# Early norm0 statistics ahead of the modulation products, with a reworked Norm schedule and redistributed modulation copies

A Trainium2 kernel in raw Bass, reviewed for correctness before it was run.

## The reference

~~~python
import jax, jax.numpy as jnp
from jax import lax
import numpy as np
D_MODEL = 1024
BATCH = 1
SEQ = 1024
DEPTH = 1
CTX_LEN = 256
GRID_W = 64
N_MOD = 9
EPS = 1e-6
D_FF = 2816
ATTN_HEADS = 8
ATTN_KV_HEADS = 2
HEAD_DIM = 64
ROPE_AXIS_DIM = HEAD_DIM // 2
ROPE_THETA = 10000.0
BLOCK_Q = 128
GLA_HEADS = 4
GLA_DK = 64
GLA_DV = 128
GLA_RANK = 16
GLA_GATE_NORM = 16.0
GLA_CHUNK = 64
ATTN_Q_W = ATTN_HEADS * HEAD_DIM
ATTN_KV_W = ATTN_KV_HEADS * HEAD_DIM
GLA_K_W = GLA_HEADS * GLA_DK
GLA_V_W = GLA_HEADS * GLA_DV
N_BRANCH = 2
IN_SIZES = (ATTN_Q_W, ATTN_KV_W, ATTN_KV_W, GLA_K_W, GLA_K_W, GLA_V_W, GLA_V_W, 2 * GLA_RANK, N_BRANCH * D_MODEL)
IN_SPLITS = tuple(int(v) for v in np.cumsum(IN_SIZES)[:-1])
IN_WIDTH = int(sum(IN_SIZES))
kernel_name = "hybrid_gqa_gla_macaron_dit_layer"
def rms_norm(x, g):
    xf = x.astype(jnp.float32)
    y = xf * lax.rsqrt(jnp.mean(xf * xf, axis=-1, keepdims=True) + EPS)
    return y.astype(x.dtype) * g
def modulate(n, shift, scale):
    return n * (1 + scale) + shift
def swiglu(n, w_up, w_down):
    a, b = jnp.split(n @ w_up, 2, axis=-1)
    return (jax.nn.silu(a) * b) @ w_down
def half_ffn(h, mod, i, g, w_up, w_down):
    shift, scale, gate = mod[..., 3 * i, :], mod[..., 3 * i + 1, :], mod[..., 3 * i + 2, :]
    return h + 0.5 * gate * swiglu(modulate(rms_norm(h, g), shift, scale), w_up, w_down)
def axial_rope(T):
    rows = T // GRID_W
    row = jnp.repeat(jnp.arange(rows, dtype=jnp.float32), GRID_W)
    col = jnp.tile(jnp.arange(GRID_W, dtype=jnp.float32), rows)
    freqs = ROPE_THETA ** (-jnp.arange(0, ROPE_AXIS_DIM, 2, dtype=jnp.float32) / ROPE_AXIS_DIM)
    ang = jnp.concatenate([row[:, None] * freqs, col[:, None] * freqs], axis=-1)
    return jnp.cos(ang)[:, None, :], jnp.sin(ang)[:, None, :]
def apply_rope(x, cos, sin):
    xf = x.astype(jnp.float32)
    x1, x2 = xf[..., :HEAD_DIM // 2], xf[..., HEAD_DIM // 2:]
    return jnp.concatenate([x1 * cos - x2 * sin, x1 * sin + x2 * cos], axis=-1).astype(x.dtype)
def attn_heads(part, n_heads, g):
    return rms_norm(part.reshape(*part.shape[:-1], n_heads, HEAD_DIM), g)
def block_attention(q, k, v):
    B, T, Hq, hd = q.shape
    Hkv = k.shape[2]
    G = Hq // Hkv
    nblk = T // BLOCK_Q
    qb = q.reshape(B, nblk, BLOCK_Q, Hkv, G, hd).transpose(1, 0, 3, 4, 2, 5)
    kt = k.transpose(0, 2, 1, 3)
    vt = v.transpose(0, 2, 1, 3)
    scale = hd ** -0.5
    def one_block(qi):
        s = jnp.einsum('bkgqd,bksd->bkgqs', qi, kt).astype(jnp.float32) * scale
        p = jax.nn.softmax(s, axis=-1).astype(vt.dtype)
        return jnp.einsum('bkgqs,bksd->bkgqd', p, vt)
    o = lax.map(one_block, qb)
    return o.transpose(1, 0, 4, 2, 3, 5).reshape(B, T, Hq * hd)
def to_heads(a, n_heads):
    B, T, _ = a.shape
    return a.reshape(B, T, n_heads, -1).transpose(0, 2, 1, 3)
def gla_chunked(q, k, v, log_a, s0):
    dtype = v.dtype
    q, k, v, log_a = (a.astype(jnp.float32) for a in (q, k, v, log_a))
    B, H, T, dk = q.shape
    dv = v.shape[-1]
    n = T // GLA_CHUNK
    def to_chunks(a):
        return jnp.moveaxis(a.reshape(B, H, n, GLA_CHUNK, a.shape[-1]), 2, 0)
    idx = jnp.arange(GLA_CHUNK)
    lower = (idx[:, None] >= idx[None, :])[:, :, None]
    def step(s, inp):
        qi, ki, vi, gi = inp
        b = jnp.cumsum(gi, axis=2)
        o_inter = jnp.einsum('bhcd,bhde->bhce', qi * jnp.exp(b), s)
        diff = b[:, :, :, None, :] - b[:, :, None, :, :]
        decay = jnp.exp(jnp.where(lower, diff, -jnp.inf))
        A = jnp.einsum('bhid,bhjd,bhijd->bhij', qi, ki, decay)
        o_intra = jnp.einsum('bhij,bhje->bhie', A, vi)
        b_last = b[:, :, -1, :]
        s_new = jnp.exp(b_last)[..., None] * s + jnp.einsum(
            'bhcd,bhce->bhde', ki * jnp.exp(b_last[:, :, None, :] - b), vi)
        return s_new, o_inter + o_intra
    s_fin, o = lax.scan(step, s0, (to_chunks(q), to_chunks(k), to_chunks(v), to_chunks(log_a)))
    o = jnp.moveaxis(o, 0, 2).reshape(B, H, T, dv)
    return o.astype(dtype), s_fin
def gla_bidirectional(parts, w_dec, b_dec, s0_f, s0_b):
    gq = to_heads(parts[3], GLA_HEADS) * (GLA_DK ** -0.5)
    gk = to_heads(parts[4], GLA_HEADS)
    gv = to_heads(parts[5], GLA_HEADS)
    low_f, low_b = jnp.split(parts[7], 2, axis=-1)
    la_f = to_heads(jax.nn.log_sigmoid((low_f @ w_dec[0] + b_dec[0]).astype(jnp.float32)) / GLA_GATE_NORM, GLA_HEADS)
    la_b = to_heads(jax.nn.log_sigmoid((low_b @ w_dec[1] + b_dec[1]).astype(jnp.float32)) / GLA_GATE_NORM, GLA_HEADS)
    o_f, s_f = gla_chunked(gq, gk, gv, la_f, s0_f)
    flip = lambda a: jnp.flip(a, axis=2)
    o_b, s_b = gla_chunked(flip(gq), flip(gk), flip(gv), flip(la_b), s0_b)
    return o_f + flip(o_b), s_f, s_b
def merge_branches(parts, attn_o, gla_o, g_gla, w_branch, b_gate, w_out):
    B, H, T, _ = gla_o.shape
    gla_o = rms_norm(gla_o.transpose(0, 2, 1, 3), g_gla).reshape(B, T, GLA_V_W) * jax.nn.silu(parts[6])
    y_attn = attn_o @ w_branch[0]
    y_gla = gla_o @ w_branch[1]
    g_attn, g_gla_b = jnp.split(jax.nn.sigmoid(parts[8] + b_gate), 2, axis=-1)
    return (g_attn * y_attn + g_gla_b * y_gla) @ w_out
def setup_inputs(seed: int = 0) -> dict:
    key = jax.random.key(seed)
    ks = jax.random.split(key, 19)
    def nrm(k, shape, scale):
        return jax.random.normal(k, shape, jnp.float32) * scale
    D = D_MODEL
    return {
        "x": nrm(ks[0], (BATCH, SEQ, D), 1.0),
        "c": nrm(ks[1], (BATCH, D), 1.0),
        "ctx": nrm(ks[2], (BATCH, CTX_LEN, D), 1.0),
        "c_ctx": nrm(ks[3], (D,), 1.0),
        "w_mod": nrm(ks[4], (DEPTH, D, N_MOD * D), 0.5 * D ** -0.5),
        "b_mod": nrm(ks[5], (DEPTH, N_MOD * D), 0.02),
        "g_norm": 1.0 + nrm(ks[6], (DEPTH, 3, D), 0.02),
        "w_ffn_up": nrm(ks[7], (DEPTH, 2, D, 2 * D_FF), D ** -0.5),
        "w_ffn_down": nrm(ks[8], (DEPTH, 2, D_FF, D), D_FF ** -0.5),
        "w_in": nrm(ks[9], (DEPTH, D, IN_WIDTH), D ** -0.5),
        "g_q": 1.0 + nrm(ks[10], (DEPTH, HEAD_DIM), 0.02),
        "g_k": 1.0 + nrm(ks[11], (DEPTH, HEAD_DIM), 0.02),
        "w_decay": nrm(ks[12], (DEPTH, 2, GLA_RANK, GLA_K_W), GLA_RANK ** -0.5),
        "b_decay": nrm(ks[13], (DEPTH, 2, GLA_K_W), 0.1),
        "g_gla": 1.0 + nrm(ks[14], (DEPTH, GLA_DV), 0.02),
        "w_branch": nrm(ks[15], (DEPTH, N_BRANCH, ATTN_Q_W, D), ATTN_Q_W ** -0.5),
        "b_gate": nrm(ks[16], (DEPTH, N_BRANCH * D), 0.1),
        "w_out": nrm(ks[17], (DEPTH, D, D), D ** -0.5),
        "g_final": 1.0 + nrm(ks[18], (D,), 0.02),
    }
def reference(x, c, ctx, c_ctx, w_mod, b_mod, g_norm, w_ffn_up, w_ffn_down, w_in, g_q, g_k,
              w_decay, b_decay, g_gla, w_branch, b_gate, w_out, g_final):
    B, T, _ = x.shape
    cos, sin = axial_rope(T)
    s_zero = jnp.zeros((B, GLA_HEADS, GLA_DK, GLA_DV), jnp.float32)
    h, hc = x, ctx
    for l in range(DEPTH):
        last = l == DEPTH - 1
        m_lat = (jax.nn.silu(c) @ w_mod[l] + b_mod[l]).reshape(B, 1, N_MOD, D_MODEL)
        m_ctx = (jax.nn.silu(c_ctx) @ w_mod[l] + b_mod[l]).reshape(N_MOD, D_MODEL)
        h = half_ffn(h, m_lat, 0, g_norm[l, 0], w_ffn_up[l, 0], w_ffn_down[l, 0])
        hc = half_ffn(hc, m_ctx, 0, g_norm[l, 0], w_ffn_up[l, 0], w_ffn_down[l, 0])
        n_lat = modulate(rms_norm(h, g_norm[l, 1]), m_lat[..., 3, :], m_lat[..., 4, :])
        n_ctx = modulate(rms_norm(hc, g_norm[l, 1]), m_ctx[3], m_ctx[4])
        p_lat = jnp.split(n_lat @ w_in[l], IN_SPLITS, axis=-1)
        p_ctx = jnp.split(n_ctx @ w_in[l], IN_SPLITS, axis=-1)
        k_ctx = attn_heads(p_ctx[1], ATTN_KV_HEADS, g_k[l])
        v_ctx = p_ctx[2].reshape(*p_ctx[2].shape[:-1], ATTN_KV_HEADS, HEAD_DIM)
        q_lat = apply_rope(attn_heads(p_lat[0], ATTN_HEADS, g_q[l]), cos, sin)
        k_lat = apply_rope(attn_heads(p_lat[1], ATTN_KV_HEADS, g_k[l]), cos, sin)
        v_lat = p_lat[2].reshape(B, T, ATTN_KV_HEADS, HEAD_DIM)
        attn_lat = block_attention(q_lat, jnp.concatenate([k_lat, k_ctx], axis=1),
                                   jnp.concatenate([v_lat, v_ctx], axis=1))
        gla_ctx, s_f, s_b = gla_bidirectional(p_ctx, w_decay[l], b_decay[l], s_zero, s_zero)
        gla_lat, _, _ = gla_bidirectional(p_lat, w_decay[l], b_decay[l], s_f, s_b)
        h = h + m_lat[..., 5, :] * merge_branches(p_lat, attn_lat, gla_lat, g_gla[l], w_branch[l], b_gate[l], w_out[l])
        if not last:
            q_ctx = attn_heads(p_ctx[0], ATTN_HEADS, g_q[l])
            attn_ctx = block_attention(q_ctx, k_ctx, v_ctx)
            hc = hc + m_ctx[5] * merge_branches(p_ctx, attn_ctx, gla_ctx, g_gla[l], w_branch[l], b_gate[l], w_out[l])
            hc = half_ffn(hc, m_ctx, 2, g_norm[l, 2], w_ffn_up[l, 1], w_ffn_down[l, 1])
        h = half_ffn(h, m_lat, 2, g_norm[l, 2], w_ffn_up[l, 1], w_ffn_down[l, 1])
    return rms_norm(h, g_final)
_drawn_inputs = setup_inputs
def setup_inputs(seed=0):
    import zlib
    import numpy as np
    out = dict(_drawn_inputs(seed))
    spreads = {}
    factors = {'ctx': 5.422,
     'c_ctx': 4.585,
     'b_mod': 3.422,
     'g_norm': 8.0,
     'g_q': 8.0,
     'g_k': 8.0,
     'w_decay': 2.808,
     'b_decay': 8.0,
     'g_gla': 8.0,
     'b_gate': 8.0,
     'g_final': 2.904}
    for name, (base, spread) in spreads.items():
        noise = np.random.default_rng([zlib.crc32(name.encode()), seed]).standard_normal(out[name].shape)
        drawn = base * np.exp(spread * noise) if base else spread * noise
        out[name] = __import__('jax').numpy.asarray(drawn.astype(out[name].dtype))
    for name, factor in factors.items():
        out[name] = (out[name] * factor).astype(out[name].dtype)
    return out
~~~

## The kernel before

This version passed the check below.

Parts that the change does not touch are left out, as marked.

~~~python
from contextlib import ExitStack
import concourse.bass as bass
from concourse import mybir
import numpy as np
F32 = mybir.dt.float32
F32R = mybir.dt.float32r
I32 = mybir.dt.int32
ALU = mybir.AluOpType
ACT = mybir.ActivationFunctionType
AX_X = mybir.AxisListType.X
P = 128
D = 1024
KT = D // P
SEQ = 1024
CTX = 256
TOK = SEQ + CTX
D_FF = 2816
EPS = 1e-6
HEADS, KV_HEADS, HD = 8, 2, 64
GLA_HEADS, DK, DV = 4, 64, 128
RANK = 16
GATE_NORM = 16.0
GRID_W = 64
ROPE_THETA = 10000.0
SCALE = HD ** -0.5
LAT = [(0, 512), (512, 512)]
ALL = LAT + [(1024, 256)]
C_Q, C_K, C_V = 0, 512, 640
C_GQ, C_GK, C_GV, C_GZ, C_LOW, C_GATE = 768, 1024, 1280, 1792, 2304, 2336
A_BMOD, A_GNORM, A_GFINAL, A_BGATE, A_C = 0, 72, 96, 104, 120
B_CCTX, B_BDEC, B_GGLA, B_GQ, B_GK = 0, 8, 12, 13, 14
B_ROWS = 15
N_LEVELS = 7
K_ID, K_ONES, K_BLK, K_PERM, K_MASK = 0, 1, 2, 3, 4
N_CONST = K_MASK + N_LEVELS
PANEL0 = 2
CHUNK = 128
N_CHUNKS = TOK // CHUNK
LAT_CHUNKS = SEQ // CHUNK
def shape_constants():
# ... lines 41 to 43 left out
    c[:, K_ONES] = 1
    c[:, K_BLK] = (i[:, None] // HD == i[None, :] // HD)
    c[i, K_PERM, i ^ (HD // 2)] = 1
    for n in range(N_LEVELS):
        half = CHUNK >> (n + 1)
        same = i[:, None] // (2 * half) == i[None, :] // (2 * half)
        other = (i[:, None] // half) != (i[None, :] // half)
        c[:, K_MASK + n] = same & other
    return c.reshape(P, N_CONST * P)
def rope_tables():
# ... lines 54 to 56 left out
    row, col = (t // GRID_W).astype(np.float32), (t % GRID_W).astype(np.float32)
    ang = np.concatenate([row[:, None] * freqs, col[:, None] * freqs], axis=-1).astype(np.float32)
    d = np.arange(P)
    sign = np.where(d % HD < HD // 2, -1, 1).astype(np.float32)
    cos, sin = np.cos(ang).T, np.sin(ang).T
    return np.stack([cos[d % axis], sin[d % axis] * sign[:, None]]).astype(np.float32)
def build(nc, x, c, ctx_in, c_ctx, w_mod, b_mod, g_norm, w_ffn_up, w_ffn_down, w_in, g_q, g_k,
          w_decay, b_decay, g_gla, w_branch, b_gate, w_out, g_final, consts, rope, out):
# ... lines 65 to 68 left out
    def sem(name):
        return stack.enter_context(nc.semaphore(name))
# ... lines 71 to 81 left out
    prod = at("prod", 170, [2, 512])
    sq = at("sq", 174, [2, 512])
    rstd = at("rstd", 178, [TOK])
    cols_a, cols_b = at("cols_a", 183, [P]), at("cols_b", 183.5, [16])
    modv = at("modv", 184, [72, 2])
    coef = at("coef", 184.75, [3, KT, 2])
    gates = at("gates", 185, [3, KT, 2])
    silu_c = at("silu_c", 185.25, [KT, 2])
    cst = at("cst", 185.5, [N_CONST, P])
    vec_a, vec_b = at("vec_a", 193, [P]), at("vec_b", 193.5, [P])
    norm_t = at("norm_t", 193, [2, 512])
    y_rows = at("y_rows", 104, [2, D])
    h1 = at("h1", 40, [KT, SEQ])
# ... lines 95 to 100 left out
    psum = stack.enter_context(nc.psum_tensor("psum", [P, 8 * 512], F32))
# ... lines 102 to 116 left out
    mod_evac = sem("mod_evac")
    coef_done = sem("coef_done")
    out_stored = [sem("out_stored0"), sem("out_stored1")]
    fin_turned, fin_evac_v, fin_evac_s = sem("fin_turned"), sem("fin_evac_v"), sem("fin_evac_s")
# ... lines 121 to 137 left out
    def three(pe, o, hi_w, lo_w, hi_x, lo_x, first, last):
        pe.matmul(o, hi_w, hi_x, start=first, stop=False)
        pe.matmul(o, hi_w, lo_x, start=False, stop=False)
        return pe.matmul(o, lo_w, hi_x, start=False, stop=last)
    MOD_BLOCKS = 9 * D // 512
    MOD_GROUP = MOD_BLOCKS // 3
    MOD_LATE = 4 * MOD_GROUP
# ... lines 145 to 152 left out
    def load_sp(sp):
        rows = lambda a: a.rearrange("(r c) -> r c", c=P)
        vec = [
            (vec_a[A_BMOD:A_BMOD + 72, :], rows(b_mod[0])),
# ... lines 157 to 174 left out
    N_VEC_DMA = 12
    def load_pe(pe):
# ... lines 177 to 193 left out
        pe.wait_ge(turn_evac_s, 10)
    def mod_pe(pe, blocks, to_turn):
        def turn(n):
            pe.wait_ge(mod_copied, n + 1)
            for q in range(4):
                m = 4 * (n % MOD_GROUP) + q
                mm = pe.transpose(ps[3 + n // MOD_GROUP][:, 2 * m:2 * m + 2],
                                  mod_row[0:2, n % 2, q * P:(q + 1) * P], ident[0:2, 0:2])
            mm.then_inc(mod_turned, 1)
        for n in blocks:
            if n >= 2:
                pe.wait_ge(mod_copied, n - 1)
            for half in range(2):
                p = 2 * n + half
                pe.wait_ge(mod_loaded[p % 3], 16 * (p // 3 + 1))
                for k in range(4):
                    mm = pe.matmul(ps[6 + n % 2][0:2, :], silu_c[:, 4 * half + k, :], mod_slot(p)[:, k, :],
                                   start=(p % 2 == 0 and k == 0), stop=(p % 2 == 1 and k == 3))
                mm.then_inc(mod_product, 1)
            if n - 2 in to_turn:
                turn(n - 2)
        for n in blocks[-2:]:
            if n in to_turn:
                turn(n)
    def mod_copy(dve, n):
        dve.wait_ge(mod_product, 2 * (n + 1))
        if n >= 2:
            dve.wait_ge(mod_turned, n - 1)
        nc.vector.tensor_copy(mod_row[0:2, n % 2, :], ps[6 + n % 2][0:2, :]).then_inc(mod_copied, 1)
    def mod_finish(dve, i):
        dve.wait_ge(mod_turned, MOD_GROUP * (i + 1))
        nc.vector.tensor_tensor(modv[:, 24 * i:24 * i + 24, :],
                                ps[3 + i][:, 0:48].rearrange("p (n s) -> p n s", s=2),
                                cols_a[:, A_BMOD + 24 * i:A_BMOD + 24 * i + 24].unsqueeze(2)
                                .to_broadcast([P, 24, 2]), ALU.add).then_inc(mod_evac, 1)
        dve.wait_ge(mod_evac, i + 1)
        nc.vector.scalar_tensor_tensor(
            coef[:, i, :, :], modv[:, 8 * (3 * i + 1):8 * (3 * i + 2), :], 1.0,
            cols_a[:, A_GNORM + 8 * i:A_GNORM + 8 * i + 8].unsqueeze(2).to_broadcast([P, 8, 2]),
            ALU.add, ALU.mult).then_inc(coef_done, 1)
        nc.vector.tensor_scalar(gates[:, i, :, :], modv[:, 8 * (3 * i + 2):8 * (3 * i + 3), :],
                                1.0 if i == 1 else 0.5, None, ALU.mult).then_inc(coef_done, 1)
    def turn_evac(nc_copy, q, done):
        for i in range(TOK // P):
            u = 2 * i + q
            nc_copy(u, h0[:, 4 * q:4 * q + 4, i * P:(i + 1) * P],
                    ps[u % 6][:, :].rearrange("p (k t) -> p k t", k=4)).then_inc(done, 1)
    def load_act(act):
        act.wait_ge(cols_copied, 3)
        nc.scalar.activation(silu_c[:, :, 0], cols_a[:, A_C:A_C + 8], ACT.Silu).then_inc(silu_c_done, 1)
        nc.scalar.activation(silu_c[:, :, 1], cols_b[:, B_CCTX:B_CCTX + 8], ACT.Silu).then_inc(silu_c_done, 1)
        def copy(u, o, i):
            act.wait_ge(turned, u + 1)
            return nc.scalar.activation(o, i, ACT.Copy)
        turn_evac(copy, 1, turn_evac_s)
    def load_dve(dve):
        nc.vector.memset(eps, EPS).then_inc(cols_copied, 1)
        dve.wait_ge(cols_ready, 2)
        nc.vector.tensor_copy(cols_a[:, :], ps[7][:, 0:P]).then_inc(cols_copied, 1)
        nc.vector.tensor_copy(cols_b[:, 0:B_ROWS], ps[7][:, P:P + B_ROWS]).then_inc(cols_copied, 1)
        def copy(u, o, i):
            dve.wait_ge(turned, u + 1)
            return nc.vector.tensor_copy(o, i)
        turn_evac(copy, 0, turn_evac_v)
        dve.wait_ge(cols_copied, 3)
    class Norm:
        sq_done, sq_used = sem("sq_done"), sem("sq_used")
        root_done, rstd_done = sem("root_done"), sem("rstd_done")
        scaled, hi_done, lo_done = sem("scaled"), sem("hi_done"), sem("lo_done")
        def __init__(self, c0, i, h, hi, lo, chunks, final=None):
            self.i, self.h, self.hi, self.lo, self.chunks, self.final = i, h, hi, lo, chunks, final
            self.c0, self.u0 = c0, KT * c0
        def normed(self, eng, c):
            eng.wait_ge(self.lo_done, self.u0 + KT * (c + 1))
        def act(self, act, ready):
            def squares(c):
                t0, w = self.chunks[c]
                for k in range(KT):
                    u = c * KT + k
                    ready(act, c, k)
                    if u >= 2:
                        act.wait_ge(self.sq_used, self.u0 + u - 1)
                    nc.scalar.activation(sq[:, u % 2, 0:w], self.h[:, k, t0:t0 + w], ACT.Square)\
                        .then_inc(self.sq_done, 1)
            squares(0)
            for c, (t0, w) in enumerate(self.chunks):
                if c + 1 < len(self.chunks):
                    squares(c + 1)
                act.wait_ge(self.sq_used, self.u0 + KT * (c + 1))
                nc.scalar.activation(rstd[:, t0:t0 + w], ps[c][:, 0:w], ACT.Sqrt, bias=eps, scale=1.0 / D)\
                    .then_inc(self.root_done, 1)
                if self.final is not None:
                    continue
                s = 1 if t0 >= SEQ else 0
                for k in range(KT):
                    u = c * KT + k
                    act.wait_ge(self.scaled, self.u0 + u + 1)
                    nc.scalar.activation(self.hi[:, k, t0:t0 + w], norm_t[:, u % 2, 0:w], ACT.Identity,
                                         bias=modv[:, 8 * 3 * self.i + k, s:s + 1]).then_inc(self.hi_done, 1)
        def pe(self, pe, before=lambda c: None):
            for c, (t0, w) in enumerate(self.chunks):
                before(c)
                for k in range(KT):
                    u = c * KT + k
                    pe.wait_ge(self.sq_done, self.u0 + u + 1)
                    pe.matmul(ps[c][:, 0:w], ones, sq[:, u % 2, 0:w], start=(k == 0), stop=(k == KT - 1))\
                        .then_inc(self.sq_used, 1)
        def dve(self, dve, after=lambda u: None):
            n = len(self.chunks)
            def lo(u):
                c, k = divmod(u, KT)
                t0, w = self.chunks[c]
                s = 1 if t0 >= SEQ else 0
                dve.wait_ge(self.hi_done, self.u0 + u + 1)
                nc.vector.scalar_tensor_tensor(self.lo[:, k, t0:t0 + w], norm_t[:, u % 2, 0:w],
                                               modv[:, 8 * 3 * self.i + k, s:s + 1],
                                               self.hi[:, k, t0:t0 + w].bitcast(F32), ALU.add, ALU.subtract)\
                    .then_inc(self.lo_done, 1)
            for c, (t0, w) in enumerate(self.chunks):
                dve.wait_ge(self.root_done, self.c0 + c + 1)
                nc.vector.reciprocal(rstd[:, t0:t0 + w], rstd[:, t0:t0 + w]).then_inc(self.rstd_done, 1)
                dve.wait_ge(self.rstd_done, self.c0 + c + 1)
                for k in range(KT):
                    u = c * KT + k
                    if self.final is not None:
                        nc.vector.scalar_tensor_tensor(self.final[:, k, t0:t0 + w], self.h[:, k, t0:t0 + w],
                                                       cols_a[:, A_GFINAL + k:A_GFINAL + k + 1],
                                                       rstd[:, t0:t0 + w], ALU.mult, ALU.mult)\
                            .then_inc(self.scaled, 1)
                        continue
                    s = 1 if t0 >= SEQ else 0
                    if u >= 2:
                        dve.wait_ge(self.lo_done, self.u0 + u - 1)
                    nc.vector.scalar_tensor_tensor(norm_t[:, u % 2, 0:w], self.h[:, k, t0:t0 + w],
                                                   coef[:, self.i, k, s:s + 1], rstd[:, t0:t0 + w],
                                                   ALU.mult, ALU.mult).then_inc(self.scaled, 1)
                    if u >= 1:
                        lo(u - 1)
                    after(u)
            if self.final is None:
                lo(n * KT - 1)
    class Ffn:
        GROUPS = D_FF // 256
        def __init__(self, tag, f, gate_i, h, norm, hid_hi, hid_lo, chunks, panel0):
            self.f, self.gate_i, self.h, self.norm = f, gate_i, h, norm
            self.hh, self.hl, self.chunks, self.panel0 = hid_hi, hid_lo, chunks, panel0
            self.up_done = sem(f"up_done_{tag}")
            self.a_free = sem(f"a_free_{tag}")
            self.b_free = sem(f"b_free_{tag}")
            self.hid_done = sem(f"hid_done_{tag}")
            self.down_done = sem(f"down_done_{tag}")
            self.down_free = sem(f"down_free_{tag}")
            self.end_panel = panel0 + 6 * self.GROUPS
            self.down_banks = (6, 7, 5) if len(chunks) == 3 else (6, 7, 2, 5)
            self.n_down = len(self.down_banks)
        def run(self, eng, body):
            with eng.Fori(0, self.GROUPS - 1) as g:
                body(g, False)
            body(self.GROUPS - 1, True)
        def panel(self, g, j):
            return (3 * g + (self.panel0 + j) // 2, (self.panel0 + j) % 2)
        def slot(self, j):
            return (self.panel0 + j) % 2
        def sp(self, sp):
            up = w_ffn_up[0, self.f].rearrange("(k p) n -> p k n", p=P)
            down = w_ffn_down[0, self.f].rearrange("(k p) n -> p k n", p=P)
# ... lines 360 to 368 left out
        def pe(self, pe):
            C = len(self.chunks)
            def body(g, last):
                for j in range(4):
                    t, half = j // 2, j % 2
                    wait_panel(pe, self.panel(g, j))
                    for c, (t0, w) in enumerate(self.chunks):
                        if j == 0:
                            self.norm.normed(pe, c)
                        pe.wait_ge(self.b_free if half else self.a_free, g * (2 * C) + (t * C + c + 1))
                        if j == 1 and c == 2:
                            pe.wait_ge(self.down_free, g * (8 * C) + self.n_down)
                        o = ps[c + 3 * half][:, 0:w]
                        for k in range(KT):
                            mm = three(pe, o, wh[:, self.slot(j), k * P:(k + 1) * P],
                                       wl[:, self.slot(j), k * P:(k + 1) * P],
                                       self.norm.hi[:, k, t0:t0 + w], self.norm.lo[:, k, t0:t0 + w],
                                       k == 0, k == KT - 1)
                        mm.then_inc(self.up_done if c < C - 1 else panel_used, 1)
                for j in range(4, 6):
                    wait_panel(pe, self.panel(g, j))
                    for n in range(4):
                        for c, (t0, w) in enumerate(self.chunks):
                            i = ((j - 4) * 4 + n) * C + c
                            if j == 4 and n == 0:
                                pe.wait_ge(self.hid_done, g * (4 * C) + 2 * (C + c) + 2)
                            pe.wait_ge(self.down_free, g * (8 * C) + (i + 1))
                            o = ps[self.down_banks[i % self.n_down]][:, 0:w]
                            for k in range(2):
                                cols = slice(k * 512 + n * P, k * 512 + (n + 1) * P)
                                mm = three(pe, o, wh[:, self.slot(j), cols], wl[:, self.slot(j), cols],
                                           self.hh[:, k, t0:t0 + w], self.hl[:, k, t0:t0 + w], k == 0, k == 1)
                            mm.then_inc(self.down_done if not (n == 3 and c == C - 1) else panel_used, 1)
            self.run(pe, body)
        def wait_up(self, eng, g, t, half, c):
            C = len(self.chunks)
# ... lines 405 to 408 left out
        def act(self, act):
            C = len(self.chunks)
            act.sem_inc(self.a_free, C)
            def body(g, last):
                for t in range(2):
                    for c, (t0, w) in enumerate(self.chunks):
                        self.wait_up(act, g, t, 0, c)
                        act.wait_ge(self.b_free, g * (2 * C) + (t * C + c + 1))
                        nc.scalar.activation(silu_a[:, c, 0:w], ps[c][:, 0:w], ACT.Silu).then_inc(self.a_free, 1)
            self.run(act, body)
        def dve(self, dve):
            C = len(self.chunks)
            dve.sem_inc(self.b_free, C)
            dve.sem_inc(self.down_free, self.n_down)
            def hidden(g, t):
                for c, (t0, w) in enumerate(self.chunks):
                    u = t * C + c
                    self.wait_up(dve, g, t, 1, c)
# ... lines 427 to 435 left out
            def residual(g, j, ns):
                for n in ns:
                    for c, (t0, w) in enumerate(self.chunks):
                        i = ((j - 4) * 4 + n) * C + c
                        if n == 3 and c == C - 1:
                            dve.wait_ge(panel_used, g * 6 + (self.panel0 + j + 1))
                        else:
# ... lines 443 to 448 left out
            def body(g, last):
                for j in range(6):
# ... lines 451 to 456 left out
                    if j >= 4:
                        residual(g, j, (0,))
                        if not (last and j == 5):
                            split_panel(dve, self.panel(g, j + 1))
                        residual(g, j, (1, 2, 3))
            self.run(dve, body)
        def wait_end(self, eng):
            eng.wait_ge(self.down_free, self.n_down + 8 * len(self.chunks) * self.GROUPS)
    def result_pe(pe, ready):
        for i in range(SEQ // P):
            ready(pe, i)
            for q in range(2):
                u = 2 * i + q
# ... lines 470 to 535 left out
    h_dram = nc.dram_tensor("h_saved", (P, KT, SEQ), F32, kind="Internal").ap()
    gate_dram = nc.dram_tensor("gates_saved", (20, P, SEQ), F32, kind="Internal").ap()
    win = [(C_K, P, ALL, lambda t0, w: k_f[:, t0:t0 + w]), (C_V, P, ALL, lambda t0, w: v_f[:, t0:t0 + w])]
    win += [(C_GK + i * P, P, ALL, lambda t0, w, i=i: gk_f[:, i, t0:t0 + w]) for i in range(2)]
    win += [(C_GV + i * P, P, ALL, lambda t0, w, i=i: gv_f[:, i, t0:t0 + w]) for i in range(4)]
# ... lines 541 to 543 left out
    N_KEPT = len(win)
# ... lines 545 to 559 left out
    def win_pe(pe, panel0, norm):
        u = 0
        for i, (_, m, chunks, _) in enumerate(win):
            p = panel0 + i
            wait_panel(pe, pn(p))
            for c, (t0, w) in enumerate(chunks):
# ... lines 566 to 569 left out
                for k in range(KT):
                    cols = slice(k * m, (k + 1) * m)
                    mm = three(pe, ps[u % 8][0:m, 0:w], wh[:, p % 2, cols], wl[:, p % 2, cols],
                               norm.hi[:, k, t0:t0 + w], norm.lo[:, k, t0:t0 + w], k == 0, k == KT - 1)
                mm.then_inc(win_done if c < len(chunks) - 1 else panel_used, 1)
                u += 1
    def win_act(act, panel0):
# ... lines 577 to 633 left out
    def gla_state_pe(pe, n_win_units):
# ... lines 635 to 642 left out
        for u, (j, c) in enumerate(dec_units):
# ... lines 644 to 646 left out
            pe.matmul(ps[u % 2][:, 0:w], wdec[0:2 * RANK, j * P:(j + 1) * P], low_f[0:2 * RANK, t0:t0 + w],
                      start=True, stop=True).then_inc(g_logit, 1)
        def turn_keys(s):
            d, ch, _, _ = steps[s]
# ... lines 651 to 672 left out
    def gla_state_act(act):
# ... lines 674 to 676 left out
        for u, (j, c) in enumerate(dec_units):
            t0, w = ALL[c]
            b = cols_b[:, B_BDEC + j:B_BDEC + j + 1]
            act.wait_ge(g_logit, u + 1)
            nc.scalar.activation(la[:, j, t0:t0 + w], ps[u % 2][:, 0:w], ACT.Abs, bias=b).then_inc(g_abs, 1)
        for j in range(4):
            act.wait_ge(g_abs, 3 * (j + 1))
            nc.scalar.activation(la[:, j, :], la[:, j, :], ACT.Exp, scale=-1.0).then_inc(g_exp, 1)
        for j in range(4):
            act.wait_ge(g_exp, j + 1)
            nc.scalar.activation(la[:, j, :], la[:, j, :], ACT.Ln, bias=1.0).then_inc(g_ln, 1)
        act.wait_ge(g_last, 4)
        nc.scalar.activation(elast[:, :, :], last[:, :, :], ACT.Exp, scale=1.0 / GATE_NORM).then_inc(g_elast, 1)
# ... lines 690 to 698 left out
    def gla_state_dve(dve):
        nc.vector.memset(wdec[0:2 * RANK, :], 0.0).then_inc(dec_zero, 1)
        for u, (j, c) in enumerate(dec_units):
# ... lines 702 to 704 left out
            nc.vector.tensor_scalar(cum[:, j, t0:t0 + w], ps[u % 2][:, 0:w], b, 0.0, ALU.add, ALU.min)\
                .then_inc(g_min, 1)
        dve.wait_ge(g_min, len(dec_units))
        for j in range(4):
            dve.wait_ge(g_ln, j + 1)
# ... lines 710 to 760 left out
    N_SCORES = N_LEVELS + 1
    def bank_of(par, cc):
        return 2 * (cc // 2) + par
    def gla_intra_pe(pe):
        for hf in range(2):
            for lv in range(N_SCORES):
# ... lines 767 to 772 left out
                if g == 0:
                    pe.wait_ge(g_state, len(steps))
                for cc in range(4):
                    for hd in range(GLA_HEADS):
# ... lines 777 to 799 left out
    def gla_intra_act(act):
        for hf in range(2):
            for d in range(2):
                if hf > 0:
                    act.wait_ge(g_oz, hf)
                tok = slice(hf * 512, (hf + 1) * 512)
                act.wait_ge(g_kt, len(steps))
                nc.scalar.activation(qdec[:, d, :, :], cum[:, 2 * d:2 * d + 2, tok], ACT.Exp,
                                     scale=1.0 / GATE_NORM).then_inc(g_qde, 1)
# ... lines 809 to 813 left out
    def gla_intra_dve(dve):
        dve.wait_ge(g_state, len(steps))
        def outputs(hf):
            dve.wait_ge(g_oz, hf + 1)
# ... lines 818 to 825 left out
        for hf in range(2):
            tok = slice(hf * 512, (hf + 1) * 512)
            if hf > 0:
                dve.wait_ge(g_sc, hf * N_SCORES)
            nc.vector.tensor_scalar(qc[:, :, :], gq_f[:, :, tok], 2 * DK ** -0.5, None, ALU.mult).then_inc(g_qk, 2)
            def differences(lv):
                g = hf * N_LEVELS + lv - 1
# ... lines 833 to 897 left out
    def gla_out_act(act):
        def square(u):
            hd, c = o_units[u]
            if u >= 2:
                act.wait_ge(o_ss, u - 1)
            nc.scalar.activation(sq[:, u % 2, :], gla_o[:, hd, c * 512:(c + 1) * 512], ACT.Square).then_inc(o_sq, 1)
        act.wait_ge(g_oc, 8)
        square(0)
        for u in range(8):
            if u < 7:
                square(u + 1)
            act.wait_ge(o_ss, u + 1)
            nc.scalar.activation(gla_r[:, u, :], ps[u % 4][:, :], ACT.Ln, bias=eps, scale=1.0 / DV).then_inc(o_ln, 1)
        for half in range(2):
            act.wait_ge(o_ln, 4 * half + 4)
            r = gla_r[:, 4 * half:4 * half + 4, :]
            nc.scalar.activation(r, r, ACT.Exp, scale=-0.5).then_inc(o_rs, 1)
    def gla_out_pe(pe):
        for u in range(8):
            pe.wait_ge(o_sq, u + 1)
            if u >= 4:
                pe.wait_ge(o_ln, u - 3)
            pe.matmul(ps[u % 4][:, :], ones, sq[:, u % 2, :], start=True, stop=True).then_inc(o_ss, 1)
    def gla_out_dve(dve):
        dve.wait_ge(z_loaded, 16)
# ... lines 923 to 951 left out
    def qk_act(act):
        def square(u):
            src, _, w = qk_src(qk_units[u])
            if u >= 2:
                act.wait_ge(k_ss, u - 1)
            nc.scalar.activation(qk_sq[:, u % 2, 0:w], src, ACT.Square).then_inc(k_sq, 1)
        for u in range(len(qk_units)):
            square(u)
        act.wait_ge(k_ss, len(qk_units))
        nc.scalar.activation(qk_c[:, :, :], ps[0][:, 0:84].rearrange("p (n h) -> p n h", h=2), ACT.Sqrt,
                             bias=eps, scale=1.0 / HD).then_inc(k_root, 1)
        act.wait_ge(k_inv, 1)
        for dst, n0, n in ((k_r[:, :, :], 0, 10), (q_r[:, 0:16, :], 10, 16), (q_r[:, 16:32, :], 26, 16)):
# ... lines 965 to 1019 left out
    def qk_dve(dve):
        dve.wait_ge(k_root, 1)
        nc.vector.reciprocal(qk_c[:, :, :], qk_c[:, :, :]).then_inc(k_inv, 1)
        dve.wait_ge(o_lo, 8)
        for n in range(3):
# ... lines 1025 to 1074 left out
    N_K_LO = sum(qk_copies)
# ... lines 1076 to 1079 left out
    Q_BLOCKS = SEQ // P
    N_STEP = HEADS * Q_BLOCKS
    N_PAIR = N_STEP // 2
    TGROUPS = [(0, 4), (4, 8), (8, 10)]
    TG = len(TGROUPS)
    K_TILES = TOK // P
# ... lines 1086 to 1091 left out
    def att_pe(pe):
# ... lines 1093 to 1134 left out
        for i in range(N_STEP + 4):
            if 2 <= i < N_STEP + 2:
                turn(i - 2, (2,))
            if i + 1 < N_STEP:
                score(i + 1, True)
            if i >= 4:
                values((i - 4) // 2, range(5, K_TILES) if i % 2 else range(0, 5))
            if 1 <= i <= N_STEP:
                turn(i - 1, (0, 1))
            if i + 2 < N_STEP:
                score(i + 2, False)
    def att_act(act):
        def exp_context(i):
            act.wait_ge(nm_done, i + 1)
            if i >= 3:
                act.wait_ge(t_done, TG * (i - 2))
            nc.scalar.activation(probs[i % 3][:, SEQ:TOK], context_scores, ACT.Exp, bias=nmax[:, i:i + 1],
                                 scale=SCALE, accum_out=rs[:, i, 1:2]).then_inc(exp_ctx, 1)
        def exp_latent(i):
            nc.scalar.activation(probs[i % 3][:, 0:SEQ], latent_scores(i), ACT.Exp, bias=nmax[:, i:i + 1],
                                 scale=SCALE, accum_out=rs[:, i, 0:1]).then_inc(exp_lat, 1)
        def high(i, groups):
            v = i // 2
            if v >= 2:
# ... lines 1159 to 1170 left out
        for i in range(N_STEP + 4):
            if i < N_STEP:
                exp_context(i)
            if 2 <= i < N_STEP + 2:
                high(i - 2, (2,))
            if i < N_STEP:
                exp_latent(i)
            if i >= 5 and i % 2 == 1:
                fold((i - 5) // 2)
            if 1 <= i <= N_STEP:
                high(i - 1, (0, 1))
    def att_dve(dve):
        def maxima(i):
# ... lines 1184 to 1186 left out
            nc.vector.reduce_max(mtot[:, i, 1:2], context_scores, AX_X).then_inc(mx_done, 1)
        def bias(i):
            dve.wait_ge(mx_done, 2 * (i + 1))
            nc.vector.tensor_scalar(nmax[:, i:i + 1], mtot[:, i, 0:1], mtot[:, i, 1:2], -SCALE, ALU.max, ALU.mult)\
# ... lines 1191 to 1198 left out
        def total(i):
            dve.wait_ge(exp_ctx, i + 1)
            dve.wait_ge(exp_lat, i + 1)
            nc.vector.tensor_tensor(rtot[:, i:i + 1], rs[:, i, 0:1], rs[:, i, 1:2], ALU.add).then_inc(rt_done, 1)
        def inverse(i):
            dve.wait_ge(rt_done, i + 1)
            nc.vector.reciprocal(rinv[:, i:i + 1], rtot[:, i:i + 1]).then_inc(ri_done, 1)
        def diagonal(i):
            dve.wait_ge(ri_done, i + 1)
            if i >= 2:
                dve.wait_ge(t_done, TG * (i - 1))
            nc.vector.tensor_scalar(diag[:, i % 2, :], ident, rinv[:, i:i + 1], None, ALU.mult).then_inc(dg_done, 1)
        def finish(v, stage):
            hd, qb = divmod(v, Q_BLOCKS // 2)
# ... lines 1213 to 1225 left out
        for i in range(N_STEP + 5):
            before = 1 <= i <= N_STEP
            if i < N_STEP:
                maxima(i)
            if before:
                total(i - 1)
            if i < N_STEP:
                bias(i)
            if before:
                inverse(i - 1)
            for r in range(TG):
                if 2 <= i < N_STEP + 2:
                    low(i - 2, r)
                if r == 0 and before:
                    diagonal(i - 1)
                if i >= 6 and i % 2 == 0:
                    finish((i - 6) // 2, r)
    gate_loaded = [sem("gate_loaded0"), sem("gate_loaded1")]
# ... lines 1244 to 1265 left out
    def merge_pe(pe, panel0):
        pe.wait_ge(a_lo, N_PAIR)
        for n in range(KT):
            p = panel0 + n
            wait_panel(pe, pn(p))
            for b, (hi, lo) in enumerate(((ah, al), (glah, glal))):
                for c, (t0, w) in enumerate(LAT):
                    u = 4 * n + 2 * b + c
                    if u >= 8:
                        pe.wait_ge(m_t2 if b else m_t1, 2 * (n - 2) + c + 1)
                    for k in range(4):
                        cols = slice((4 * b + k) * P, (4 * b + k + 1) * P)
                        mm = three(pe, ps[u % 8][:, :], wh[:, p % 2, cols], wl[:, p % 2, cols],
                                   hi[:, k, t0:t0 + w], lo[:, k, t0:t0 + w], k == 0, k == 3)
                    mm.then_inc(m_done if (b, c) != (1, 1) else panel_used, 1)
        pe.wait_ge(m_lo, 16)
# ... lines 1282 to 1293 left out
    def merge_dve(dve, panel0):
# ... lines 1295 to 1316 left out
                nc.vector.tensor_tensor(ml[:, n, t0:t0 + w], ma[:, c, :], mh[:, n, t0:t0 + w].bitcast(F32),
                                        ALU.subtract).then_inc(m_lo, 1)
        for n in range(KT):
            p = panel0 + KT + n
            if n + 1 < KT:
                split_panel(dve, pn(p + 1))
            if n == 0:
                dve.wait_ge(h_back, 16)
            for c, (t0, w) in enumerate(LAT):
                if c == 0:
                    dve.wait_ge(w_done, n + 1)
                else:
                    dve.wait_ge(panel_used, p + 1)
                hk = h1[:, n, t0:t0 + w]
                nc.vector.scalar_tensor_tensor(hk, ps[(2 * n + c) % 8][:, :], gates[:, 1, n, 0:1], hk,
                                               ALU.mult, ALU.add).then_inc(w_res, 1)
    norm0 = Norm(0, 0, h0, nh0, nl0, ALL)
    ffn0 = Ffn("f0", 0, 0, h0, norm0, hidh0, hidl0, ALL, PANEL0)
    norm1 = Norm(3, 1, h0, nh0, nl0, ALL)
    win_p0 = ffn0.end_panel
    merge_p0 = win_p0 + len(win)
    norm2 = Norm(6, 2, h1, n1h, n1l, LAT)
    ffn1_p0 = merge_p0 + 2 * KT
    ffn1 = Ffn("f1", 1, 2, h1, norm2, hidh1, hidl1, LAT, ffn1_p0)
    norm3 = Norm(8, 0, h1, None, None, LAT, final=y_fin)
    def once(f):
        return lambda eng, c, k: f(eng) if (c, k) == (0, 0) else None
    block = stack.enter_context(nc.Block())
    @block.sync
    def _(sp):
        load_sp(sp)
        ffn0.sp(sp)
        win_sp(sp, win_p0, ffn0, norm1)
        gla_setup_sp(sp)
        gla_out_sp(sp)
        qk_sp(sp)
        merge_sp(sp, merge_p0)
        ffn1.sp(sp)
        result_sp(sp)
    @block.scalar
    def _(act):
        load_act(act)
        def ready0(act):
            act.wait_ge(turn_evac_v, 10)
            act.wait_ge(turn_evac_s, 10)
            act.wait_ge(coef_done, 2)
        norm0.act(act, once(ready0))
        ffn0.act(act)
        norm1.act(act, once(ffn0.wait_end))
        win_act(act, win_p0)
        gla_state_act(act)
        gla_intra_act(act)
        gla_out_act(act)
        qk_act(act)
        att_act(act)
        norm2.act(act, once(lambda a: a.wait_ge(w_res, 16)))
        ffn1.act(act)
        norm3.act(act, once(ffn1.wait_end))
        result_copy(act, 1, lambda o, i: nc.scalar.activation(o, i, ACT.Copy), fin_evac_s)
    @block.tensor
    def _(pe):
        pe.sem_inc(panel_used, PANEL0)
        load_pe(pe)
        mod_pe(pe, range(0, MOD_GROUP), range(0, MOD_GROUP))
        norm0.pe(pe, lambda c: mod_pe(pe, range(MOD_GROUP, MOD_GROUP + 2), ()) if c == 2 else None)
        mod_pe(pe, range(MOD_GROUP + 2, 2 * MOD_GROUP), range(MOD_GROUP, 2 * MOD_GROUP))
        ffn0.pe(pe)
        norm1.pe(pe)
        win_pe(pe, win_p0, norm1)
        gla_state_pe(pe, len(win_units))
        gla_intra_pe(pe)
        gla_out_pe(pe)
        qk_pe(pe)
        att_pe(pe)
        merge_pe(pe, merge_p0)
        norm2.pe(pe)
        ffn1.pe(pe)
        norm3.pe(pe)
        result_pe(pe, lambda pe, i: pe.wait_ge(norm3.scaled, norm3.u0 + KT * (1 + i // 4)) if i % 4 == 0 else None)
    @block.vector
    def _(dve):
        dve.sem_inc(panel_split, 2 * PANEL0)
        load_dve(dve)
        dve.wait_ge(turn_evac_s, 10)
        for n in range(MOD_GROUP):
            mod_copy(dve, n)
        mod_finish(dve, 0)
        due = {3: 6, 5: 7, 11: 8, 14: 9, 18: 10, 22: 11}
        norm0.dve(dve, lambda u: mod_copy(dve, due[u]) if u in due else None)
        split_panel(dve, pn(PANEL0))
        mod_finish(dve, 1)
        ffn0.dve(dve)
        ffn0.wait_end(dve)
        split_panel(dve, pn(win_p0))
        norm1.dve(dve)
        win_dve(dve, win_p0)
        dve.wait_ge(win_evac, len(win_units))
        gla_state_dve(dve)
        gla_intra_dve(dve)
        gla_out_dve(dve)
        qk_dve(dve)
        att_dve(dve)
        merge_dve(dve, merge_p0)
        dve.wait_ge(w_res, 16)
        split_panel(dve, pn(ffn1_p0))
        norm2.dve(dve)
        ffn1.dve(dve)
        ffn1.wait_end(dve)
        norm3.dve(dve)
        result_copy(dve, 0, lambda o, i: nc.vector.tensor_copy(o, i), fin_evac_v)
    stack.close()
_INS = ["x", "c", "ctx", "c_ctx", "w_mod", "b_mod", "g_norm", "w_ffn_up", "w_ffn_down", "w_in", "g_q", "g_k",
        "w_decay", "b_decay", "g_gla", "w_branch", "b_gate", "w_out", "g_final"]
_OUTS = [((1, SEQ, D), "float32")]
def kernel(**inputs):
    import numpy as _np
    import concourse.bacc as _bacc
    from concourse import mybir as _mybir
    from concourse.bass_utils import run_bass_kernel_spmd as _run
    nc = _bacc.Bacc("TRN2", target_bir_lowering=False, num_devices=1)
    arrays, args = {}, []
    given = {name: _np.ascontiguousarray(inputs[name]) for name in _INS}
    given["shape_consts"] = shape_constants()
    given["rope_tables"] = rope_tables()
    for name, a in given.items():
        arrays[f"in_{name}_dram"] = a
        args.append(nc.dram_tensor(f"in_{name}_dram", a.shape, _mybir.dt.from_np(a.dtype), kind="ExternalInput").ap())
    for i, (shape, dtype) in enumerate(_OUTS):
        dt = _mybir.dt.from_np(_np.dtype(dtype))
        args.append(nc.dram_tensor(f"out_{i}_dram", shape, dt, kind="ExternalOutput").ap())
    build(nc, *args)
    r = _run(nc, [arrays], core_ids=[0])
    got = tuple(r.results[0][f"out_{i}_dram"] for i in range(len(_OUTS)))
    return got[0]
~~~

## The change

The change moves the first RMS norm's squares, partition sums, roots and reciprocals ahead of the modulation matmuls, because they depend only on the transposed input. `Norm.act` is split into `square`, `root` and `high`, with an `early` mode for norm0. The other norms interleave the next chunk's squares with the current chunk's high-part writes. The second modulation group becomes one PE call, its vector copies are spread at new points, and the last two follow the first panel split.

~~~diff
--- before.py
+++ after.py
@@ -264,42 +264,58 @@
             self.i, self.h, self.hi, self.lo, self.chunks, self.final = i, h, hi, lo, chunks, final
             self.c0, self.u0 = c0, KT * c0
         def normed(self, eng, c):
             eng.wait_ge(self.lo_done, self.u0 + KT * (c + 1))
-        def act(self, act, ready):
-            def squares(c):
+        def act(self, act, ready, early=False):
+            C = len(self.chunks)
+            def square(c, k):
                 t0, w = self.chunks[c]
-                for k in range(KT):
-                    u = c * KT + k
-                    ready(act, c, k)
-                    if u >= 2:
-                        act.wait_ge(self.sq_used, self.u0 + u - 1)
-                    nc.scalar.activation(sq[:, u % 2, 0:w], self.h[:, k, t0:t0 + w], ACT.Square)\
-                        .then_inc(self.sq_done, 1)
-            squares(0)
-            for c, (t0, w) in enumerate(self.chunks):
-                if c + 1 < len(self.chunks):
-                    squares(c + 1)
+                u = c * KT + k
+                ready(act, c, k)
+                if u >= 2:
+                    act.wait_ge(self.sq_used, self.u0 + u - 1)
+                nc.scalar.activation(sq[:, u % 2, 0:w], self.h[:, k, t0:t0 + w], ACT.Square)\
+                    .then_inc(self.sq_done, 1)
+            def root(c):
+                t0, w = self.chunks[c]
                 act.wait_ge(self.sq_used, self.u0 + KT * (c + 1))
                 nc.scalar.activation(rstd[:, t0:t0 + w], ps[c][:, 0:w], ACT.Sqrt, bias=eps, scale=1.0 / D)\
                     .then_inc(self.root_done, 1)
-                if self.final is not None:
-                    continue
+            def high(c, k):
+                t0, w = self.chunks[c]
                 s = 1 if t0 >= SEQ else 0
+                u = c * KT + k
+                act.wait_ge(self.scaled, self.u0 + u + 1)
+                nc.scalar.activation(self.hi[:, k, t0:t0 + w], norm_t[:, u % 2, 0:w], ACT.Identity,
+                                     bias=modv[:, 8 * 3 * self.i + k, s:s + 1]).then_inc(self.hi_done, 1)
+            if early:
+                for c in range(C):
+                    for k in range(KT):
+                        square(c, k)
+                    root(c)
+            else:
                 for k in range(KT):
-                    u = c * KT + k
-                    act.wait_ge(self.scaled, self.u0 + u + 1)
-                    nc.scalar.activation(self.hi[:, k, t0:t0 + w], norm_t[:, u % 2, 0:w], ACT.Identity,
-                                         bias=modv[:, 8 * 3 * self.i + k, s:s + 1]).then_inc(self.hi_done, 1)
-        def pe(self, pe, before=lambda c: None):
+                    square(0, k)
+            for c in range(C):
+                if not early:
+                    root(c)
+                for k in range(KT):
+                    if self.final is None:
+                        high(c, k)
+                    if c + 1 < C and not early:
+                        square(c + 1, k)
+        def pe(self, pe):
             for c, (t0, w) in enumerate(self.chunks):
-                before(c)
                 for k in range(KT):
                     u = c * KT + k
                     pe.wait_ge(self.sq_done, self.u0 + u + 1)
                     pe.matmul(ps[c][:, 0:w], ones, sq[:, u % 2, 0:w], start=(k == 0), stop=(k == KT - 1))\
                         .then_inc(self.sq_used, 1)
-        def dve(self, dve, after=lambda u: None):
+        def inverse(self, dve, c):
+            t0, w = self.chunks[c]
+            dve.wait_ge(self.root_done, self.c0 + c + 1)
+            nc.vector.reciprocal(rstd[:, t0:t0 + w], rstd[:, t0:t0 + w]).then_inc(self.rstd_done, 1)
+        def dve(self, dve, after=lambda u: None, early=False):
             n = len(self.chunks)
             def lo(u):
                 c, k = divmod(u, KT)
                 t0, w = self.chunks[c]
@@ -309,10 +325,10 @@
                                                modv[:, 8 * 3 * self.i + k, s:s + 1],
                                                self.hi[:, k, t0:t0 + w].bitcast(F32), ALU.add, ALU.subtract)\
                     .then_inc(self.lo_done, 1)
             for c, (t0, w) in enumerate(self.chunks):
-                dve.wait_ge(self.root_done, self.c0 + c + 1)
-                nc.vector.reciprocal(rstd[:, t0:t0 + w], rstd[:, t0:t0 + w]).then_inc(self.rstd_done, 1)
+                if not early:
+                    self.inverse(dve, c)
                 dve.wait_ge(self.rstd_done, self.c0 + c + 1)
                 for k in range(KT):
                     u = c * KT + k
                     if self.final is not None:
@@ -1358,10 +1374,9 @@
         load_act(act)
         def ready0(act):
             act.wait_ge(turn_evac_v, 10)
             act.wait_ge(turn_evac_s, 10)
-            act.wait_ge(coef_done, 2)
-        norm0.act(act, once(ready0))
+        norm0.act(act, once(ready0), early=True)
         ffn0.act(act)
         norm1.act(act, once(ffn0.wait_end))
         win_act(act, win_p0)
         gla_state_act(act)
@@ -1376,11 +1391,11 @@
     @block.tensor
     def _(pe):
         pe.sem_inc(panel_used, PANEL0)
         load_pe(pe)
+        norm0.pe(pe)
         mod_pe(pe, range(0, MOD_GROUP), range(0, MOD_GROUP))
-        norm0.pe(pe, lambda c: mod_pe(pe, range(MOD_GROUP, MOD_GROUP + 2), ()) if c == 2 else None)
-        mod_pe(pe, range(MOD_GROUP + 2, 2 * MOD_GROUP), range(MOD_GROUP, 2 * MOD_GROUP))
+        mod_pe(pe, range(MOD_GROUP, 2 * MOD_GROUP), range(MOD_GROUP, 2 * MOD_GROUP))
         ffn0.pe(pe)
         norm1.pe(pe)
         win_pe(pe, win_p0, norm1)
         gla_state_pe(pe, len(win_units))
@@ -1397,14 +1412,18 @@
     def _(dve):
         dve.sem_inc(panel_split, 2 * PANEL0)
         load_dve(dve)
         dve.wait_ge(turn_evac_s, 10)
+        for c in range(len(ALL)):
+            norm0.inverse(dve, c)
         for n in range(MOD_GROUP):
             mod_copy(dve, n)
         mod_finish(dve, 0)
-        due = {3: 6, 5: 7, 11: 8, 14: 9, 18: 10, 22: 11}
-        norm0.dve(dve, lambda u: mod_copy(dve, due[u]) if u in due else None)
+        due = {4: 6, 9: 7, 13: 8, 18: 9}
+        norm0.dve(dve, lambda u: mod_copy(dve, due[u]) if u in due else None, early=True)
         split_panel(dve, pn(PANEL0))
+        for n in range(MOD_GROUP + len(due), 2 * MOD_GROUP):
+            mod_copy(dve, n)
         mod_finish(dve, 1)
         ffn0.dve(dve)
         ffn0.wait_end(dve)
         split_panel(dve, pn(win_p0))
~~~

## The check

The check is the build for the chip, then a run in the instruction-level simulator with its race detector on. The run must end, and the outputs must be finite and agree with the reference within bounds. The ways it can end:

A. it passes
B. a data race: two accesses to the same memory (SBUF, PSUM or DRAM) that nothing orders, a PSUM bank conflict among them
C. a semaphore race: a wait that different increments can meet, or an increment or clear that is not ordered with a wait and can change what the wait sees
D. deadlock or hang: instructions wait on each other for ever, whether the build finds the cycle, the simulator stops, or the run times out
E. NaN or inf turns up in an output or on the way
F. wrong values: finite, but they differ from the reference by more than the check allows
G. a read of memory that was never written or still holds another tile's data, or an access out of bounds
H. the build refuses the kernel: no space, an operand or instruction that the hardware rules do not allow, or a check of the builder such as low-precision accumulation
I. the chip stops the program with an error

## The review, before the run

**Least trusted place: `coef` between `mod_finish(dve, 0)` and `norm0.dve`.**
- `mod_finish` writes `coef[:, 0, :, :]` on the Vector engine with `.then_inc(coef_done, 1)`, then writes `gates`. `norm0.dve` reads `coef[:, self.i, k, s:s+1]` as a pointer scalar on the same engine.
- Before the change an order came through ACT. `ready0` held the first square on `act.wait_ge(coef_done, 2)`, so `root_done` could not rise until `coef` was complete, and DVE waited on `root_done` before its first scale.
- Now `ready0` no longer waits on `coef_done`, and the three `norm0.inverse(dve, c)` calls run before any modulation copy.
- At u=0 the only wait left is `dve.wait_ge(self.rstd_done, 1)`. The early reciprocals, issued before `coef` was written, already meet it.
- At u=0 `lo_done` is not waited on. At u=1 the scale is also issued before `lo(0)` waits on `hi_done`. Reads of `coef[:, 0, 0, 0:1]` and `coef[:, 0, 1, 0:1]` therefore follow the write with no semaphore between. No visible code now waits on `coef_done`.
- Program order is not enough. The Trainium skill's VectorE page says the drain does not make a same-engine read-after-write safe, and a `[P,1]` scalar operand is its measured stale case.
- That page also says one intervening op hides the effect on silicon. The `gates` op sits between here, so values may come out right, but that is not an ordering edge.
- The kernel treats such pairs as needing a wait even with other ops between: `mod_evac` inside `mod_finish`, `rstd_done` after the reciprocal, and `rt_done` in `inverse(i)` although `bias` intervenes.

**`modv` read by ACT in `high`: safe.** ACT waits on `scaled`. DVE increments it after `dve.wait_ge(mod_evac, i + 1)`, which covers the `modv` write.

**`gates[:, 0]`: safe.** The residuals run long after `lo` has waited on `hi_done`, which follows a later DVE completion.

**PSUM banks: safe.** norm0 sums go to `ps[0..2]`; mod products use `ps[6]`, `ps[7]` and turns use `ps[3]`, `ps[4]`. The first square waits for ten evacuations on each engine, so the x transposes have left banks 0 to 5. `root(c)` reads its bank after `sq_used` reaches 8(c+1).

**`sq` and `rstd`: safe.** `square` waits `sq_used >= u-1` for its two slots. Each `rstd` slice is covered by `rstd_done >= c+1`. `eps` is covered by `cols_copied >= 3` in `load_act`.

**Mod chain counts: no cycle.**
- Copies 6, 7, 8, 9 sit at u=4, 9, 13, 18 and need `mod_product` 14, 16, 18, 20 and `mod_turned` 5, 6, 7, 8.
- PE block 8 needs `mod_copied` 7, block 9 needs 8, block 10 needs 9 and block 11 needs 10. All are met by copy 9.
- Products therefore reach 24 before copies 10 and 11. Turns 10 and 11 wait for 11 and 12, and `mod_finish(1)` waits for 12 turns.

**`split_panel(PANEL0)` before copies 10 and 11: second doubt.** DVE has now waited only for `mod_product` 20, where it had waited for 24. If `mod_slot` shares bytes with `wh` or `wl`, blocks 10 and 11 may still be read while the split writes. The placement is not shown. Such a fault would also be a race.

**Other norms: safe.** ACT runs `root(c)`, then `high(c, k)`, then `square(c+1, k)`. PE needs only `sq_done` and DVE needs only `root_done` and `hi_done`, so no cycle forms. `c0` and `u0` still match 8 increments per chunk. The final norm skips `high` and still emits squares and roots.

**Numerics and shapes:** formulas, dtypes and slices are unchanged.

Chances: A 10%, B 83%, C 1%, D 3%, E 0%, F 1%, G 1%, H 1%, I 0%.

Forecast: B

## The result

The version failed with a data race.

~~~text
RaceCondition: Single-core race (core 0)
READ(coef_72) without proper synchronization with prior op WRITE(coef_72) which is DVE instruction #24, but this READ is only synchronized with DVE instructions through #23.
Prior Instruction I-10913 : DVE TensorScalarPtr wait:S[mod_evac]>=1 out=[dt.float32@coef_72_set:[[48, 128], [1, 16]]] in=[dt.float32@modv_71_set+16:[[144, 128], [1, 16]], 1, dt.float32@cols_a_69_set+72:[[128, 128], [1, 8], [0, 2]]] op0=AluOpType.add reverse0=False op1=AluOpType.mult reverse1=False apply_transpose=False is_tensor_scalar_addr=False is_scalar_tensor_tensor=True is_tensor_tensor_scan=False negate_second_output=False  update:S[coef_done]++1
Current Instruction I-10916 : DVE TensorScalarPtr wait:S[rstd_done]>=1 out=[dt.float32@norm_t_78_set:[[1024, 128], [1, 512]]] in=[dt.float32@h0_49_set:[[10240, 128], [1, 512]], dt.float32@coef_72_set:[[48, 128], [1, 1]], dt.float32@rstd_68_set:[[1280, 128], [1, 512]]] op0=AluOpType.mult reverse0=False op1=AluOpType.mult reverse1=False apply_transpose=False is_tensor_scalar_addr=False is_scalar_tensor_tensor=True is_tensor_tensor_scan=False negate_second_output=False  update:S[scaled]++1
~~~

## The repair

A later version passed the same check. Against the failing version:

~~~diff
--- before.py
+++ after.py
@@ -310,18 +310,20 @@
                     pe.wait_ge(self.sq_done, self.u0 + u + 1)
                     pe.matmul(ps[c][:, 0:w], ones, sq[:, u % 2, 0:w], start=(k == 0), stop=(k == KT - 1))\
                         .then_inc(self.sq_used, 1)
         def inverse(self, dve, c):
             t0, w = self.chunks[c]
             dve.wait_ge(self.root_done, self.c0 + c + 1)
             nc.vector.reciprocal(rstd[:, t0:t0 + w], rstd[:, t0:t0 + w]).then_inc(self.rstd_done, 1)
         def dve(self, dve, after=lambda u: None, early=False):
             n = len(self.chunks)
+            if self.final is None:
+                dve.wait_ge(coef_done, 2 * (self.i + 1))
             def lo(u):
                 c, k = divmod(u, KT)
                 t0, w = self.chunks[c]
                 s = 1 if t0 >= SEQ else 0
                 dve.wait_ge(self.hi_done, self.u0 + u + 1)
                 nc.vector.scalar_tensor_tensor(self.lo[:, k, t0:t0 + w], norm_t[:, u % 2, 0:w],
                                                modv[:, 8 * 3 * self.i + k, s:s + 1],
                                                self.hi[:, k, t0:t0 + w].bitcast(F32), ALU.add, ALU.subtract)\
                     .then_inc(self.lo_done, 1)
~~~

## Why

**The fault.** `mod_finish(dve, 0)` writes `coef[:, 0, :, :]` on the Vector engine with `.then_inc(coef_done, 1)`. `norm0.dve` then reads `coef[:, self.i, k, s:s + 1]` as a `[P, 1]` scalar on the same engine. The change left no wait that makes the read follow the completion of the write.

**The old order.**
- One such order went round through other engines. `ready0` held ACT's first square on `act.wait_ge(coef_done, 2)`.
- The square fed PE through `sq_done`, PE fed ACT's root through `sq_used`, and DVE's reciprocal waited on `root_done`.
- DVE's wait on `root_done` therefore implied that `coef` was complete.

**The new order.** That wait is gone, and `norm0.inverse(dve, c)` runs for all three chunks before the first `mod_copy`. When the first scale waits on `rstd_done` 1, a reciprocal issued before `coef` was written has already met it.

**The numbers in the message.** Counting DVE engine instructions from one:
- `memset` and two column copies are 1 to 3.
- Ten `turn_evac` copies are 4 to 13.
- Three reciprocals are 14 to 16.
- Six `mod_copy` are 17 to 22.
- The `modv` add is 23, the `coef` write 24, the `gates` multiply 25.

DVE's last useful wait is `dve.wait_ge(mod_evac, i + 1)` in front of the `coef` write, which proves completion through 23. The scale adds only `rstd_done` 1, which is instruction 14. Hence the write is "DVE instruction #24" and the read is synchronized "through #23". The printed read starts `coef`, `h0`, `rstd` and `norm_t` at offset zero, so it is u=0.

By the code, u=1 is exposed in the same way. From u=2 on, `lo(0)` has waited on `hi_done`, which ACT raises after waiting on `scaled`, and that is a later DVE completion.

**The repair.** The two added lines put `dve.wait_ge(coef_done, 2 * (self.i + 1))` at the head of `Norm.dve` when `self.final is None`. For norm0 the count is 2. At that point only `mod_finish(0)` has incremented the semaphore, once for `coef` and once for `gates`, so both writes must be complete. DVE's waits are in order, so one wait covers every later scale. This is a real completion edge, so it cures the fault and does not merely silence the check. The final norm skips it because it reads `cols_a`, not `coef`.

For norm1 and norm2 the same line asks for 4 and 6. The report concerns norm0's read, so they are not what removes it; the version before the change passed without them.

**Why the old line cannot simply return.** With `ready0` waiting on `coef_done`, DVE would stand at `root_done` in `inverse`, ahead in its code of the `mod_finish(0)` that raises `coef_done`. ACT would stand at `coef_done`, ahead in its code of the root that raises `root_done`. Each would wait for the other (not run).

**Not involved.** The split into `square`, `root` and `high`, the interleaved squares of the other norms, the new `due` table and the later copies 10 and 11 are unchanged in the version that passed. The evidence does not show whether the failing run would have given wrong values.

## On a chip

Probably little harm in this exact sequence, though nothing guarantees it. The Trainium skill's VectorE page measured a `[P,1]` scalar operand read stale straight after its same-engine write, and found that one intervening DVE op removed it; here the `gates` multiply stands between. No chip run of this kernel is shown.

## The review in hindsight

The review named the fault and the letter. The deciding step was to ask what `rstd_done` proves once the reciprocals have moved: "The early reciprocals, issued before `coef` was written, already meet it." It followed the removed `coef_done` wait through ACT and `root_done` back to DVE, and saw that this detour had been an order between two DVE instructions. It also refused to take program order or the intervening `gates` op as an edge, and supported that with the kernel's own waits on `mod_evac` and `rt_done`.

It placed the exposed reads at u=0 and u=1. The tool reported u=0, and the code supports u=1.

Its second doubt, the `split_panel(dve, pn(PANEL0))` ahead of copies 10 and 11, was left open because `mod_slot` is not shown. The repaired version keeps that order and passed, so the doubt is closed as far as this check goes. One example in the review is loose: nothing stands between the `modv` write and the `coef` write around `mod_evac`, so that wait shows only that the kernel does not rely on program order, while `rt_done` shows a wait kept with another op between.

## What to carry to other kernels

When a wait on one engine is removed, list every order it carried through other engines, including order between two instructions of a third engine. When a producer is hoisted, check what each wait on its semaphore still proves, because an early increment can satisfy the wait while proving nothing about later writes. A small table written and then read as a per-partition scalar on one Vector queue needs a wait or an explicit drain between the two that proves the write complete; a wait on the write's own semaphore at the consumer is the easiest to check.
